# A change to a kernel

A Trainium2 kernel in raw Bass. Each change is traced through the code before it is run; then its result is given, and at the end why.

## The inputs

From the reference program:

~~~python
D_MODEL = 1024
BATCH = 1
SEQ = 512
DEPTH = 2
GRID_W = 64
CTX_LEN = 256
N_HEADS = 8
QK_NOPE = 64
QK_ROPE = 32
V_HEAD = 64
Q_LORA = 384
KV_LORA = 256
W_ATTN_IN = Q_LORA + KV_LORA + QK_ROPE
ATTN_SCALE = 1.0 / math.sqrt(QK_NOPE + QK_ROPE)
Q_BLOCK = 128
ROPE_THETA = 10000.0
FOURIER_GROUPS = 6
FOURIER_GROUP_W = 64
W_FOURIER = FOURIER_GROUPS * FOURIER_GROUP_W
SSM_GROUP_W = 16
SSM_GROUPS = 24
SSM_STATE = 64
W_SSM = SSM_GROUPS * SSM_GROUP_W
W_IN = W_ATTN_IN + W_FOURIER + W_SSM
N_BRANCH = 3
D_FF = 4 * D_MODEL
EPS = 1e-6
kernel_name = "hybrid_mla_fnet_s5_prefix_block"
~~~

The reference program's inputs, by name, type and shape:

~~~text
x: float32 [1, 512, 1024]
c: float32 [1, 1024]
ctx: float32 [1, 256, 1024]
c_ctx: float32 [1024]
ada_w: float32 [2, 1024, 6144]
ada_b: float32 [2, 6144]
ln1: float32 [2, 1024]
ln2: float32 [2, 1024]
w_in: float32 [2, 1024, 1440]
q_norm: float32 [2, 384]
w_uq: float32 [2, 384, 768]
kv_norm: float32 [2, 256]
w_ukv: float32 [2, 256, 1024]
ssm_a_re: float32 [2, 2, 24, 64]
ssm_a_im: float32 [2, 2, 24, 64]
ssm_log_step: float32 [2, 2, 24]
ssm_b_re: float32 [2, 2, 24, 64, 16]
ssm_b_im: float32 [2, 2, 24, 64, 16]
ssm_c_re: float32 [2, 2, 24, 16, 64]
ssm_c_im: float32 [2, 2, 24, 16, 64]
ssm_d: float32 [2, 384]
w_glu: float32 [2, 384, 384]
b_glu: float32 [2, 384]
w_br_attn: float32 [2, 512, 1024]
w_br_fourier: float32 [2, 384, 1024]
w_br_ssm: float32 [2, 384, 1024]
w_gate: float32 [2, 1024, 3072]
b_gate: float32 [2, 3072]
w_out: float32 [2, 1024, 1024]
w_mlp1: float32 [2, 1024, 4096]
w_mlp2: float32 [2, 4096, 1024]
final_norm: float32 [1024]
~~~

## The kernel

This version passes the check below. Parts that the changes do not touch are left out, as marked.

~~~python
from contextlib import ExitStack
import numpy as np
import concourse.bass as bass
from concourse import mybir
F32 = mybir.dt.float32
F32R = mybir.dt.float32r
ALU = mybir.AluOpType
ACT = mybir.ActivationFunctionType
AXX = mybir.AxisListType.X
P = 128
D = 1024
KD = D // P
LAT, CTX = 512, 256
TOK = LAT + CTX
DEPTH = 2
# ... lines 16 to 18 left out
KQ, KKV = QL // P, KVL // P
SCALE = 1.0 / float(np.sqrt(NOPE + ROPE))
GROUPS, GP, NS = 24, 16, 64
# ... lines 22 to 36 left out
N_IN, N_GATES, N_BRANCH, N_OUT, QUARTERS = 12, 24, 10, 8, 4
N_PAIRS = 4
GATES, BRANCHES = N_IN, N_IN + N_GATES + N_PAIRS
OUTS = BRANCHES + N_BRANCH
MLP = OUTS + N_OUT
N_TILES = MLP + QUARTERS * 16
ENDS = (2, 5, 9)
# ... lines 44 to 46 left out
    before, between = 16, 5 - (l == 0)
    gates = [("gate", k) for k in range(3 - 2 * l, N_GATES)]
    return (gates[:before - 1] + [("y", i) for i in range(3)] + gates[before - 1:before - 1 + between]
            + [("glu", o) for o in range(3)] + gates[before - 1 + between:]
            + [("key", 0), ("query", 0), ("query", 1)])
# ... lines 52 to 76 stand in the diff
IN_PAIRS = ((0, 1, 2, 3, 1, 2, 0, 1, 2, 0, 1, 0), (0, 1, 2, 3, 1, 2, 0, 1, 0, 2, 3, 1))
FIRST_GATE = (1, 3)
# ... lines 79 to 83 left out
def ada_tile(row, k):
    return (k // 4) * 8 + 4 * row + k % 4 if row < 2 else row * KD + k
FULL = 4
# ... lines 87 to 89 left out
EARLY = tuple(np.cumsum([0, 2 * KD, 4 * GROUPS, DEPTH * ADA_TILES, DEPTH * 2 * KD, P]).tolist())
class Signal:
    def __init__(self, sem, book):
        self.sem, self.book, self.new = sem, book, {}
        self.n, self.body, self.first = 0, None, 0
    def mark(self, key, by=1):
        self.n += by
        self.new[key] = (self.n, self.body)
        return by
    def at(self, key, turn=0):
        n, body = self.book.get(key, (1, None))
        if body is not None:
            n = turn * self.book["loop", body] + n
        return n
    def start_loop(self, name):
        self.body, self.first = name, self.n
# ... lines 106 to 110 left out
def build(nc, A, out, book):
    ctx = ExitStack()
    with ctx:
        BASE = 1152
        EXTRA, CONST = BASE, BASE + 15744
# ... lines 116 to 118 left out
        def at(name, off, shape, dt=F32):
            return nc.alloc_sbuf_tensor_at(name, shape, dt, offset=off)
# ... lines 121 to 135 left out
        ada_b = part(2).rearrange("p (l t) -> p l t", l=DEPTH)
        ln = part(3).rearrange("p (l w k) -> p l w k", l=DEPTH, w=2)
        ident = part(4)
        ones = const("ones", [P, P])
        rope = const("rope", [P, TOK])
        ada = const("ada", [P, DEPTH, ADA_TILES, 2])
# ... lines 142 to 153 left out
        root_h = const("root_h", [P, 2, 6])
# ... lines 155 to 159 left out
        def rest(name, off, shape, dt=F32):
# ... lines 161 to 199 left out
        mh = rest("mh", 0, [P, KD, TOK], F32R)
        ml = rest("ml", 24576, [P, KD, TOK], F32R)
# ... lines 202 to 215 left out
        diag_h = rest("diag_h", 107520, [P, TOK])
# ... lines 217 to 223 left out
        midh = rest("midh", 0, [P, KD, TOK], F32R)
        midl = rest("midl", 24576, [P, KD, TOK], F32R)
        mr = rest("mr", 73728, [P, 2, TOK])
        ms = rest("ms", 79872, [P, 2, TOK])
# ... lines 228 to 239 left out
        L0.bin = [rest(f"bin0{j}", o, [P, 2, SG, CH, GP]) for j, o in enumerate((67584, 71680, 39936, 44032))]
# ... lines 241 to 248 left out
        L1.bin = [rest(f"bin1{j}", W + 5120 * j, [P, 2, SG, CH, GP]) for j in range(2)]
# ... lines 250 to 263 left out
        dot_w = [at(f"dot_w{j}", EXTRA + 4096 * j, [P, D]) for j in range(DOT_SLOTS)]
        rows_first = rest("rows_first", 7168, [P, 2, 256])
        rows_mixer = at("rows_mixer", EXTRA + 12288, [P, 256])
        ps = ctx.enter_context(nc.psum_tensor("ps", [P, 4, 1024], F32))
# ... lines 268 to 277 left out
        def signal(name):
            signals.append(Signal(ctx.enter_context(nc.semaphore(name)), book.setdefault(name, {})))
# ... lines 280 to 286 left out
        ada_ready = signal("ada_ready")
# ... lines 288 to 290 left out
        w_used = signal("w_used")
# ... lines 292 to 294 left out
        vec_ready = signal("vec_ready")
        dot_used = signal("dot_used")
# ... lines 297 to 299 left out
        prep_act = signal("prep_act")
# ... lines 301 to 313 left out
        diag_ready = signal("diag_ready")
# ... lines 315 to 388 left out
        x_add = signal("x_add")
# ... lines 390 to 407 left out
        def product(pe, p, w, kts, xh, xl, n, first, last):
            ins = None
            for i, (kw, kx) in enumerate(kts):
                for j, (ww, xx) in enumerate(((whi, xh), (whi, xl), (wlo, xh))):
                    for h, a, b in halves_of(n):
                        ins = pe.matmul(bank(p, h, a, b), ww[:, w % W_SLOTS, kw * P:(kw + 1) * P],
                                        xx[:, kx, a:b], start=(first and i == 0 and j == 0),
                                        stop=(last and i == len(kts) - 1 and j == 2))
            return ins
# ... lines 417 to 426 left out
        def product_step(pe, p, w, k, xh, xl, n):
            return product(pe, p, w, [(k, k)], xh, xl, n, k == 0, k == KD - 1)
# ... lines 429 to 439 stand in the diff
            pe.wait_ge(w_split.sem, 2 * (t + 1))
        def half_spans(n):
            m = n // 2
            return ((0, 0, m, 0),), (((1, m, LAT, 0), (1, LAT, n, 1)) if n > LAT else ((1, m, n, 0),))
        def added(key, k, h=None):
            l, w = key
            what = (l, k) if w == 2 else (l - 1, "mlp", QUARTERS - 1, k)
            return what if h is None else (*what, h)
        def end_bank(key, n, k, h):
            l, w = key
            p, b = END_BANKS[l if w == 2 else l - 1][h][k - FULL]
# ... lines 451 to 563 left out
        def pe_turn(pe, i):
            _, rows, o = ada_home(i)
# ... lines 566 to 570 left out
        def act_rows(act, i):
            sums, rows, _ = ada_home(i)
            act.wait_ge(ada_used.sem, ada_used.at(8 * i + 7))
            if i in ADA_AFTER:
                act.wait_ge(ada_turned.sem, ada_turned.at(ADA_AFTER[i]))
            act.copy(rows, sums).then_inc(ada_row.sem, ada_row.mark(i))
        def dve_ada(dve, i):
            l, b = divmod(i, ADA_BLOCKS)
            o = ada_home(i)[2].rearrange("p (q j c) -> p q j c", q=2, c=2)
            dve.wait_ge(ada_turned.sem, ada_turned.at(i))
            dve.tensor_tensor(ada[:, l, 8 * b:8 * b + 8, :].rearrange("p (j q) c -> p q j c", q=2), o,
# ... lines 582 to 606 stand in the diff
                ada_ready.sem, ada_ready.mark("dots"))
            dve.wait_ge(ada_ready.sem, ada_ready.at("dots"))
# ... lines 609 to 611 left out
        def dve_gain(dve, l, w, k0, k1, n):
            r0 = ada_tile((1, 4)[w], k0)
            dve.scalar_tensor_tensor(gain[:, l, w, k0:k1, 0:n], ada[:, l, r0:r0 + k1 - k0, 0:n], 1.0,
                                     ln[:, l, w, k0:k1].unsqueeze(2).to_broadcast([P, k1 - k0, n]),
                                     ALU.add, ALU.mult).then_inc(ada_ready.sem, ada_ready.mark(("gain", l, w, k0)))
            dve.wait_ge(ada_ready.sem, ada_ready.at(("gain", l, w, k0)))
        def first_gain_constant(dve, i):
            k0 = 4 * i
            dve.scalar_tensor_tensor(gain[:, 0, 0, k0:k0 + 4], ada_b[:, 0, 8 * i + 4:8 * i + 8].unsqueeze(2).to_broadcast([P, 4, 2]),
                                     1.0, ln[:, 0, 0, k0:k0 + 4].unsqueeze(2).to_broadcast([P, 4, 2]),
                                     ALU.add, ALU.mult).then_inc(ada_ready.sem, ada_ready.mark(("constant", i)))
        def first_gain(dve, i):
# ... lines 624 to 626 left out
            dve.tensor_tensor(o, o, ln[:, 0, 0, k0:k0 + 4].rearrange("p (j q) -> p q j", q=2).unsqueeze(3).to_broadcast(
                [P, 2, 2, 2]), ALU.mult).then_inc(ada_ready.sem, ada_ready.mark(("scaled", i)))
            dve.wait_ge(ada_ready.sem, ada_ready.at(("scaled", i)))
# ... lines 630 to 644 stand in the diff
                    ins = pe.transpose(half_bank(l, h)[:, (2 * j + ri) * P:(2 * j + ri + 1) * P],
                                       s5[l].bin[c % len(s5[l].bin)][:, ri, 2 * (h % 2) + j].rearrange("p s q -> p (s q)"), ident[:, :])
            ins.then_inc(prep_pe.sem, prep_pe.mark((l, "bin", h)))
        def pe_kernels(pe, l, c):
            pe.wait_ge(prep_dve.sem, prep_dve.at((l, "out", c)))
            if l and c:
                pe.wait_ge(prep_act.sem, prep_act.at((l, "v", c - 1)))
            elif c >= 2:
                pe.wait_ge(prep_act.sem, prep_act.at((l, "v", c - 2)))
            o, cz = kernel_bank(l, c), s5[l].cz[c % len(s5[l].cz)]
            for d in range(2):
                for ri in range(2):
                    for j in range(SG):
                        ins = pe.matmul(o[32 * j:32 * j + GP, 112 - 112 * d:240 - 112 * d], s5[l].bbz[:, d, ri, SG * c + j, :],
                                        cz[:, ri, j, 2 * d:2 * d + CH, :].rearrange("p a b -> p (a b)"),
                                        start=(d == 0 and ri == 0), stop=(d == 1 and ri == 1), skip_group_check=True)
            ins.then_inc(prep_pe.sem, prep_pe.mark((l, "v", c)))
        def act_half(act, l, h):
            act.wait_ge(prep_pe.sem, prep_pe.at((l, "bin", h)))
            c = h // 2
            if l == 0:
                o = bint[:, 2 * h:2 * h + 2]
            else:
                if c and h % 2 == 0:
                    act.wait_ge(bin_stored.sem, bin_stored.at(c - 1))
                o = binT[:, 2 * (h % 2):2 * (h % 2) + 2]
            act.copy(o.rearrange("p g r s -> p (g r s)"), half_bank(l, h)).then_inc(
                prep_act.sem, prep_act.mark((l, "bin", h)))
            if l and h % 2:
                act.wait_ge(prep_act.sem, prep_act.at((l, "bin", h)))
                act.dma_start(bin_d[:, 1024 * c:1024 * c + 1024], binT[:].rearrange("p g r s -> p (g r s)")).then_inc(
                    bin_stored.sem, bin_stored.mark(c, 16))
        def act_kernels(act, l, c):
            u = c % 2
            act.wait_ge(prep_pe.sem, prep_pe.at((l, "v", c)))
            if c >= 2:
                act.wait_ge(v_stored[u].sem, v_stored[u].at((l, c - 2)))
            act.copy(s5[l].vsb[:, u, :], kernel_bank(l, c)).then_inc(prep_act.sem, prep_act.mark((l, "v", c)))
        def store_outputs(sp, l, c):
            u = c % len(s5[l].cz)
            sp.wait_ge(prep_dve.sem, prep_dve.at((l, "out", c)))
            sp.dma_start(cout_d[l].rearrange("p (r g s) -> p r g s", r=2, g=GROUPS)[:, :, SG * c:SG * c + SG, :],
                         s5[l].cz[u][:, :, :, 1:CH + 1, :].rearrange("p r g a b -> p r g (a b)")).then_inc(
                             c_stored[u].sem, c_stored[u].mark((l, c), 16))
        def store_kernels(sp, l, c):
            u = c % 2
            sp.wait_ge(prep_act.sem, prep_act.at((l, "v", c)))
            for j in range(SG):
                v = s5[l].vsb[32 * j:32 * j + GP, u, 0:P]
                window = bass.AP(v.tensor, v.offset, [v.ap[0], (GP, CH), (1, P)])
                sp.dma_start(toep_d[l].rearrange("(r p) g f -> p r g f", p=GP)[:, :, SG * c + j, :], window).then_inc(
                    v_stored[u].sem, v_stored[u].mark((l, c), 16))
# ... lines 697 to 716 left out
        def pe_layer(pe, l):
            n, ncl = (TOK, NC) if l == 0 else (LAT, NCL)
            t0 = l * N_TILES
            full = [(k, k) for k in range(KD)]
# ... lines 721 to 812 left out
                pe.wait_ge(prep_act.sem, prep_act.at((0, "bin", 11)))
# ... lines 814 to 932 left out
            order = slots(l)
# ... lines 934 to 970 left out
            def branch(seq):
# ... lines 972 to 984 left out
                first = ENDS[j] + 1 - len(xs)
# ... lines 986 to 998 left out
            for h2 in range(4):
# ... lines 1000 to 1012 left out
                def mix(g, third):
# ... lines 1014 to 1018 left out
                    for c in kb:
                        if c // 2 != third:
                            continue
                        for j in range(2):
                            ins = pe.matmul(ps[j * VH:(j + 1) * VH, 3, 256 * g:256 * g + 256],
                                            vv[:, c, j * VH:(j + 1) * VH], pts[pt_slot(l, h2, g)][:, j, c, :],
# ... lines 1025 to 1031 stand in the diff
                    pe.wait_ge(k_lo.sem, k_lo.at((l, 0, 1)))
                    scores(0)
# ... lines 1034 to 1041 left out
                for u, (j, b) in enumerate(units):
# ... lines 1043 to 1053 left out
                    if h2 == 0 and u == 0:
                        pe.wait_ge(v_act.sem, v_act.at((l, 0)))
# ... lines 1056 to 1062 stand in the diff
                            for s in (u - 3, u - 2):
                                pe_ada(pe, 8 * modulation + s)
                if h2 < 3:
                    project_q(h2 + 1, 0, range(2, KQ))
                    pe.wait_ge(pt_evac.sem, pt_evac.at((l, h2, len(units) - 1)))
                    project_k(h2 + 1)
                    pe.wait_ge(exp_ready.sem, exp_ready.at((l, h2, len(units) - 1)))
# ... lines 1070 to 1076 stand in the diff
                        mix(groups - 1, third)
# ... lines 1078 to 1095 stand in the diff
            for t in range(3, QUARTERS * 16 - 4):
                q, m = divmod(t, 16)
                p = mlp_pair(l, t)
                before = mlp_before(l, t)
                if before >= 0:
                    pq_, pm = divmod(before, 16)
                    if pm < KD:
                        pe.wait_ge(relu_ready.sem, relu_ready.at((l, pq_, pm)))
                    else:
                        pe.wait_ge(x_add.sem, x_add.at((l, "mlp", pq_, pm - KD)))
                wait_w(pe, base + t)
                if m < KD:
                    product(pe, p, base + t, full, hh, hl, n, True, True).then_inc(
                        w_used.sem, w_used.mark(base + t))
                elif m == KD:
                    for k in range(KD):
                        pe.wait_ge(midl_ready.sem, midl_ready.at((l, q, k)))
                        ins = product_step(pe, p, base + t, k, midh, midl, n)
                    ins.then_inc(w_used.sem, w_used.mark(base + t))
                elif m > KD:
# ... lines 1116 to 1129 stand in the diff
        @block.tensor
        def _(pe):
# ... lines 1132 to 1143 left out
        w_main = A["w_main"]
        n_all = DEPTH * N_TILES
        @block.sync
        def _(sp):
            def load_ada(step):
                w, slot = ada_slot(step)
                sp.dma_start(w[:], A["ada_w"][step]).then_inc(ada_full[slot].sem, ada_full[slot].mark(step, 16))
            def load_w(t):
                if t >= RAW_SLOTS:
                    sp.wait_ge(w_split.sem, 2 * (t - RAW_SLOTS + 1))
# ... lines 1154 to 1164 stand in the diff
                    x_part[j].sem, x_part[j].mark(0, 16))
            for step in range(2):
# ... lines 1167 to 1175 left out
                load_ada(step)
            for t in range(3, n_all):
# ... lines 1178 to 1187 stand in the diff
                    sp.wait_ge(w_used.sem, w_used.at(gate_tile(N_GATES - 1)))
                    for step in range(8 * ADA_FIRST, 8 * ADA_MIXER):
                        if step >= 8 * ADA_FIRST + 3:
                            sp.wait_ge(ada_used.sem, ada_used.at(step - 3))
                        load_ada(step)
                ahead = t - W_SLOTS - RAW_SLOTS
                if ahead == OUTS:
# ... lines 1195 to 1213 stand in the diff
                    sp.dma_start(out[:, k, 256 * h:256 * h + 256], xo[:, k, 256 * h:256 * h + 256]).then_inc(
                        out_stored.sem, out_stored.mark((k, h), 16))
            sp.wait_ge(out_stored.sem, out_stored.at((KD - 1, 1)))
        @block.gpsimd
        def _(pool):
            def split(t0, u, i):
                pool.wait_ge(raw_full[u % 2].sem, i * 32 + 16 * (u // 2 + 1))
                if t0:
                    pool.wait_ge(w_used.sem, i * 4 + (u - 3))
# ... lines 1223 to 1227 left out
                pool.tensor_scalar(whi[:, u, :], raw[:, u % 2, :], 1.0, 0.0, ALU.mult, ALU.add).then_inc(
# ... lines 1229 to 1237 left out
        def act_square(act, key, n, k, h=None):
            a, b = (0, n) if h is None else (h * (n // 2), (h + 1) * (n // 2))
            if key != (0, 1):
                act.wait_ge(x_add.sem, x_add.at(added(key, k, h)))
# ... lines 1242 to 1278 left out
        def act_hi_half(act, key, n, k, h):
            l, w = key
            at_ = ada_tile(0 if w == 1 else 3, k)
# ... lines 1282 to 1287 left out
        def act_hi(act, l, w, n, k):
            at_ = ada_tile(0 if w == 1 else 3, k)
# ... lines 1290 to 1298 left out
        def act_layer(act, l):
# ... lines 1300 to 1328 left out
            def square(j):
                src, m = (zkv[:, j], TOK) if j < KKV else (zq[:, j - KKV], n)
                act.activation(sq_s[:, j, 0:m], src[:, 0:m], ACT.Square).then_inc(sn_sq.sem, sn_sq.mark((l, j)))
            def square_high(j):
                src, m = (zkv[:, j], TOK) if j < KKV else (zq[:, j - KKV], n)
# ... lines 1334 to 1512 left out
            order = slots(l)
# ... lines 1514 to 1562 left out
            for h2 in range(4):
# ... lines 1564 to 1568 left out
                def exponent(u):
# ... lines 1570 to 1573 left out
                    act.activation(pr[:, u % 3, a:TOK], ps[:, u % 2, a:TOK], ACT.Exp,
                                                      bias=nmx[:, u % 4:u % 4 + 1], scale=1.0,
                                                      accum_out=sm[:, u % 4:u % 4 + 1]).then_inc(
# ... lines 1577 to 1581 left out
                for u, (j, b) in enumerate(units):
                    if u + 1 < len(units):
                        exponent(u + 1)
                    if h2 == 1 and u < 6:
                        hi, src = ((osh, osm), (ofh, of))[u // 3]
                        if u == 3:
                            act.wait_ge(fr_moved.sem, fr_moved.at(l))
                        act.copy(hi[:, u % 3, 0:n], src[:, u % 3, 0:n]).then_inc(os_hi.sem, os_hi.mark((l, u)))
# ... lines 1590 to 1592 left out
                    if u % 4 == 0 and groups * h2 + g >= 2:
                        before, done = divmod(groups * h2 + g - 2, groups)
                        act.wait_ge(pv_done.sem, pv_done.at((l, before, done)))
                    k0 = 0 if b < 4 else 4
# ... lines 1597 to 1603 stand in the diff
                if h2 == 3:
                    act.wait_ge(pv_done.sem, pv_done.at((l, 3, groups - 2)))
                    load_gates(1)
                    if l == 0:
                        act.wait_ge(ada_turned.sem, ada_turned.at(ADA_MIXER - 1))
# ... lines 1609 to 1617 left out
            act.dma_start(x[:, :, :], A["x_t"] if l == 0 else x_d).then_inc(x_in.sem, x_in.mark(("out", l), 16))
            for m in range(KD):
                act.wait_ge(m_ready.sem, m_ready.at((l, m)))
                act.mul(mh[:, m, 0:n], mf[:, m % 2, 0:n], 0.5).then_inc(msplit_h.sem, msplit_h.mark((l, m)))
# ... lines 1622 to 1627 left out
            for t in range(QUARTERS * 16):
                q, m = divmod(t, 16)
                if m < KD:
                    act.wait_ge(w_used.sem, w_used.at(base + t))
                    if m >= 2:
                        act.wait_ge(msq_ready.sem, msq_ready.at((l, q, m - 2)))
                    act.activation(halved(mr[:, m % 2, 0:n], n), pair(mlp_pair(l, t), n), ACT.Relu).then_inc(
                        relu_ready.sem, relu_ready.mark((l, q, m)))
                    act.wait_ge(relu_ready.sem, relu_ready.at((l, q, m)))
                    act.activation(midh[:, m, 0:n], mr[:, m % 2, 0:n], ACT.Square).then_inc(
                        midh_ready.sem, midh_ready.mark((l, q, m)))
                if l == 0:
                    if t == 1:
                        load_ab(act, 1)
# ... lines 1642 to 1655 stand in the diff
            act.dma_start(s5[l].abuf[:, 0:3, :], A["ssm_a"][l]).then_inc(prep_loaded.sem, prep_loaded.mark((l, "a"), 16))
            act.dma_start(s5[l].b_in[:], A["ssm_b"][l]).then_inc(prep_loaded.sem, prep_loaded.mark(l, 16))
        def load_c(act, l):
            act.dma_start(s5[l].c_in[:], A["ssm_c"][l]).then_inc(prep_c_loaded.sem, prep_c_loaded.mark(l, 16))
        @block.scalar
        def _(act):
            act.dma_start(early[:], A["early"]).then_inc(early_in.sem, early_in.mark(0, 16))
            act.wait_ge(ones_ready.sem, ones_ready.at(1))
            act.activation(sm[:, 0:1], eps_col[:, 0:1], ACT.Silu).then_inc(silu_ready.sem, silu_ready.mark("table"))
            act.wait_ge(early_in.sem, early_in.at(0))
            act.activation(svec[:, :, 0:2], cvec, ACT.Silu).then_inc(silu_ready.sem, silu_ready.mark(0))
# ... lines 1667 to 1676 left out
        def add_squares(dve, key, k, n, h=None):
            a, b = (0, n) if h is None else (h * (n // 2), (h + 1) * (n // 2))
            dve.wait_ge(sq_ready.sem, sq_ready.at((key, k) if h is None else (key, k, h)))
            if k > 1:
                dve.wait_ge(sq_used.sem, sq_used.at((key, k - 1) if h is None or k == FULL else (key, k - 1, h)))
            if k:
                dve.tensor_tensor(sqa[:, a:b], sqt[:, 0, a:b] if k == 1 else sqa[:, a:b], sqt[:, k % 2, a:b],
                                  ALU.add).then_inc(sq_used.sem, sq_used.mark((key, k) if h is None else (key, k, h)))
        def first_invert(dve):
# ... lines 1686 to 1689 left out
            shape = [P, TOK // P, P]
            dve.tensor_tensor(diag[:, :].rearrange("p (b t) -> p b t", t=P), ident[:, :].unsqueeze(1).to_broadcast(shape),
                              root[:, 0:TOK // 64:2].unsqueeze(2).to_broadcast(shape), ALU.mult).then_inc(
                                  diag_ready.sem, diag_ready.mark(key))
        def invert(dve, key, n, h):
            dve.wait_ge(rms_ready.sem, rms_ready.at((key, h)))
# ... lines 1696 to 1707 stand in the diff
                dve.wait_ge(rstd_spread.sem, rstd_spread.at((key, h)))
            if key == (DEPTH, 1):
# ... lines 1710 to 1715 left out
            for _, a, b, s in half_spans(n)[h]:
# ... lines 1717 to 1723 left out
        def low_half(dve, key, n, k, h):
# ... lines 1725 to 1728 left out
            at_ = ada_tile(0 if w == 1 else 3, k)
# ... lines 1730 to 1734 left out
        def residual_half(dve, key, n, k, h, w):
# ... lines 1736 to 1739 left out
            l, row = (key[0], 2) if key[1] == 2 else (key[0] - 1, 5)
# ... lines 1741 to 1771 left out
        def dve_norm(dve, l, w, n, first=0, last=KD):
            def lo(k):
                dve.wait_ge(hi_ready.sem, hi_ready.at((l, w, k)))
                at_ = ada_tile(0 if w == 1 else 3, k)
# ... lines 1776 to 1800 left out
        def dve_layer(dve, l):
            n, ncl = (TOK, NC) if l == 0 else (LAT, NCL)
            order = slots(l)
# ... lines 1804 to 1875 left out
                        scan.sem, scan.mark((l, c, "sum")))
                    dve.wait_ge(scan.sem, scan.at((l, c, "sum")))
# ... lines 1878 to 1889 left out
                        scan.sem, scan.mark((l, c, "sum")))
                    dve.wait_ge(scan.sem, scan.at((l, c, "sum")))
# ... lines 1892 to 1909 left out
            done = 0
            for j, c in enumerate(SCAN_LOW[l]):
                steps(done, c)
                square_low(j)
                done = c
# ... lines 1915 to 1999 left out
            for h2 in range(4):
# ... lines 2001 to 2033 left out
                else:
                    for i in range(3):
                        dve.wait_ge(os_hi.sem, os_hi.at((l, 3 + i)))
# ... lines 2037 to 2043 stand in the diff
                dve.tensor_tensor(oal[:, h2, 0:n], ps[:, 3, 0:n], oah[:, h2, 0:n].bitcast(F32),
                                                    ALU.subtract).then_inc(ol_ready.sem, ol_ready.mark((l, h2)))
            def split_low(m):
                dve.wait_ge(msplit_h.sem, msplit_h.at((l, m)))
                dve.scalar_tensor_tensor(ml[:, m, 0:n], mf[:, m % 2, 0:n], 0.5, mh[:, m, 0:n].bitcast(F32),
                                         ALU.mult, ALU.subtract).then_inc(msplit_l.sem, msplit_l.mark((l, m)))
            def branch_ready(m, j):
                b = 10 * m + ENDS[j]
                if b % 8 == 7:
                    dve.wait_ge(w_used.sem, w_used.at(l * N_TILES + BRANCHES + b // 8))
                else:
                    dve.wait_ge(br_done.sem, br_done.at((l, m, j)))
            for m in range(KD):
                dve.wait_ge(gl_in[m % 2].sem, gl_in[m % 2].at((l, m)))
                for j in range(3):
# ... lines 2059 to 2063 left out
                    dve.scalar_tensor_tensor(halved((acc, tmp, tmp)[j][:, 0:n], n), halved(gl[m % 2][:, j, 0:n], n), 1.0,
                                             pair(3 * m + j, n), ALU.add, ALU.mult).then_inc(
                                                 br_dve.sem, br_dve.mark((l, m, j)))
                    if j == 1:
                        dve.wait_ge(br_dve.sem, br_dve.at((l, m, 1)))
                        dve.tensor_tensor(acc[:, 0:n], acc[:, 0:n], tmp[:, 0:n], ALU.add).then_inc(
# ... lines 2070 to 2072 left out
                    if j == 2:
                        dve.wait_ge(br_dve.sem, br_dve.at((l, m, 2)))
                        dve.tensor_tensor(mf[:, m % 2, 0:n], acc[:, 0:n], tmp[:, 0:n], ALU.add).then_inc(
                            m_ready.sem, m_ready.mark((l, m)))
            split_low(KD - 1)
            def residual(m, p, row):
                for h, a, b, s in ((0, 0, 512, 0),) if n <= 512 else ((0, 0, 384, 0), (1, 384, 512, 0), (1, 512, 768, 1)):
                    c = 512 * h + a - 384 * h
                    ins = dve.scalar_tensor_tensor(x[:, m, a:b], ps[:, p % 4, c:c + b - a],
                                                   ada[:, l, ada_tile(row, m), s:s + 1],
                                                   x[:, m, a:b], ALU.mult, ALU.add)
                return ins
            dve.wait_ge(x_in.sem, x_in.at(("out", l)))
            for m in range(FULL):
                dve.wait_ge(w_used.sem, w_used.at(l * N_TILES + OUTS + m))
                residual(m, m % 3, 2).then_inc(x_add.sem, x_add.mark((l, m)))
                if m:
                    add_squares(dve, (l, 2), m - 1, n)
            dve_end(dve, (l, 2), n, l * N_TILES + OUTS + FULL)
            dve.wait_ge(lo_ready.sem, lo_ready.at((l, 2, KD - 1, 1)))
            base = l * N_TILES + MLP
            for t in range(QUARTERS * 16 - 4):
                q, m = divmod(t, 16)
                if m < KD:
# ... lines 2097 to 2107 stand in the diff
                    dve.wait_ge(w_used.sem, w_used.at(base + t))
                    residual(m, mlp_pair(l, t), 5).then_inc(x_add.sem, x_add.mark((l, "mlp", q, m)))
                    if q == QUARTERS - 1 and m:
                        add_squares(dve, (l + 1, 1), m - 1, n)
                if l == 0:
# ... lines 2113 to 2128 stand in the diff
            ins.then_inc(prep_dve.sem, prep_dve.mark(key))
            dve.wait_ge(prep_dve.sem, prep_dve.at(key))
        steps_done = [0]
        def tt(dve, o, a, b, op, key=None):
# ... lines 2133 to 2138 left out
        def stt(dve, o, a, c, b, op1, op2, key=None):
# ... lines 2140 to 2186 left out
        def doubled(dve, l, by):
            pw8, (t1, t2) = s5[l].pw8, s5[l].t_in
            src, dst, f = pw8[:, 1:1 + by], pw8[:, 1 + by:1 + 2 * by], pw8[:, by]
# ... lines 2190 to 2231 left out
        def wide(dve, mat, pows, g0, n_, o, t, negate, key):
            shape = [P, SG, n_, GP]
# ... lines 2234 to 2241 left out
                dve.wait_ge(prep_pe.sem, prep_pe.at((l, "bin", 2 * (c - turns) + 1)))
# ... lines 2243 to 2249 left out
                    dve.wait_ge(prep_pe.sem, prep_pe.at((l, "bin", 2 * S5_PARTS - 1)))
# ... lines 2251 to 2255 left out
        def _(dve):
# ... lines 2257 to 2274 left out
def lay_out(inp):
    f = np.ascontiguousarray
    a = {k: np.asarray(v) for k, v in inp.items()}
    L = DEPTH
    rows = np.concatenate([a["x"][0], a["ctx"][0]], 0)
    t = {"x_t": f(rows.T.reshape(KD, P, TOK).transpose(1, 0, 2))}
    def tiles(w):
        k, m = w.shape
        return w.reshape(k // P, P, m // P, P).transpose(2, 1, 0, 3).reshape(m // P, P, k)
    def cols(v):
        return np.moveaxis(v.reshape(*v.shape[:-1], -1, P), -1, 0)
# ... lines 2286 to 2292 stand in the diff
    t["b_gate"] = f(cols(a["b_gate"]))
    t["b_glu"] = f(cols(a["b_glu"]))
# ... lines 2295 to 2301 left out
    for l in range(L):
# ... lines 2303 to 2305 left out
        kr = np.concatenate([kr, kr[:, swap]], 1)
# ... lines 2307 to 2345 left out
        np.eye(P, dtype=np.float32))], 1))
# ... lines 2347 to 2373 left out
    for _ in range(2):
# ... lines 2375 to 2381 left out
~~~

## The check

Each version is built for the chip and then run in the instruction-level simulator with its race detector on. The run must end, and the outputs must be finite and agree with the reference within bounds. A version can fail by a data race, a semaphore race, a deadlock, NaN or inf, wrong values, a read of memory that it has not written, or a refusal by the build. The simulator fills memory that was never written with NaN and refuses most reads of bytes that still belong to an earlier tile.

## Change 1, to the kernel above

~~~diff
--- before.py
+++ after.py
@@ -52,25 +52,32 @@
 RAW_SLOTS, W_SLOTS = 2, 4
 ADA_TILES = 48
 ADA_BLOCKS = ADA_TILES // 8
-ADA_FIRST, ADA_MIXER = 2, ADA_BLOCKS
-ADA_AFTER = {3: 2, 4: 3, 5: 4}
+ADA_FIRST, ADA_MIXER = 2, ADA_BLOCKS - 1
+ADA_AFTER = {3: 2, 4: 3}
 DOT_SLOTS, DOT_AHEAD = 2, 6
-VECTOR_AT = 3
-def dots_of(t):
-    if t <= VECTOR_AT or t == SECOND_AT:
-        return 0
-    if t % 16 < 8:
-        return 0 if t in (22, 32, 38, 48) else 2 if t in (50, 52, 54) else 1
-    return 2 if t in (13, 14, 15, 56, 57, 58, 59) or 16 <= t < 48 and t % 2 and t != 45 else 1
-SECOND_AT = 46
-DOT_AT = tuple(t for t in range(64) for _ in range(dots_of(t)))[:64]
-assert DOT_AT[ADA_TILES - 1] < SECOND_AT < DOT_AT[ADA_TILES]
-DOTS = len(DOT_AT)
-assert DOTS == 64
-DOT_ITEMS = ("vector",) + tuple(range(ADA_TILES)) + ("second",) + tuple(range(ADA_TILES, DOTS))
+ROW5 = ADA_TILES - KD
+ROW5_FIRST = ADA_TILES
+IN_TABLES, OUT_TABLES = (24, 25, 27, 28, 30, 31), (40, 41, 43, 44, 46, 47)
+DOT_KINDS = ((0, 0, ROW5, KD, 2), (1, 0, ROW5, KD, 7), (1, 1, 0, 2 * KD, 11), (0, 1, 0, ADA_TILES, 20))
+VECTORS_AT = (2, 7, 19)
+def dot_plan():
+    items, c, t, free = [], None, 0, 0
+    for col, layer, first, n, start in DOT_KINDS:
+        if col != c:
+            items.append(("vector", col, VECTORS_AT[sum(i[0] == "vector" for i in items)]))
+            c = col
+        t, free = max(t, start), 0 if start > t else free
+        for a in range(first, first + n):
+            while free == 2 or t in IN_TABLES + OUT_TABLES:
+                t, free = t + 1, 0
+            items.append(("dot", col, t, layer, a))
+            free += 1
+    return items
+DOT_ITEMS = dot_plan()
+assert all(i[2] < QUARTERS * 16 - 6 for i in DOT_ITEMS)
 S5_PARTS = 6
 SG = GROUPS // S5_PARTS
-MLP_IN, MLP_OUT = 24, 40
+TABLE_LAG = 2
 FIRST_STORES = {15: (("out", 0), ("out", 1)), 16: (("out", 2), ("kernel", 0), ("kernel", 1)),
                 17: (("out", 3), ("out", 4), ("kernel", 2), ("kernel", 3)),
                 18: (("out", 5), ("kernel", 4), ("kernel", 5))}
@@ -429,11 +436,11 @@
         def mlp_pair(l, t):
             if l:
                 return t % 4
-            return t if t < 3 else (t - 3) % 2
+            return t if t < 4 else (t - 3) % 2
         def mlp_before(l, t):
             if l:
                 return t - 4
-            return t - 3 if t < 5 else t - 2
+            return (-1, 1, 0)[t - 3] if t < 6 else t - 2
         def pt_slot(l, h2, g):
             return ((TOK if l == 0 else LAT) // 256 * h2 + g + 1) % 2
         def wait_w(pe, t):
@@ -582,25 +589,30 @@
                               ada_b[:, l, 8 * b:8 * b + 8].rearrange("p (j q) -> p q j", q=2).unsqueeze(3).to_broadcast(
                                   [P, 2, 4, 2]), ALU.add).then_inc(ada_ready.sem, ada_ready.mark(i))
             dve.wait_ge(ada_ready.sem, ada_ready.at(i))
-        def act_vector(act, c):
-            i = DOT_ITEMS.index(("vector", "second")[c])
+        def act_vector(act, i):
+            _, c, t = DOT_ITEMS[i]
             act.wait_ge(dot_full[i % DOT_SLOTS].sem, dot_full[i % DOT_SLOTS].at(i))
-            if c:
-                act.wait_ge(dot_used.sem, dot_used.at(ADA_TILES - 1))
+            if i:
+                act.wait_ge(dot_used.sem, dot_used.at(i - 1))
             else:
                 act.wait_ge(relu_ready.sem, relu_ready.at((0, 0, 2)))
-            act.activation(ps[:, 2, :], dot_w[i % DOT_SLOTS][:, :], ACT.Silu).then_inc(vec_ready.sem, vec_ready.mark(c))
-        def dve_dot(dve, j):
-            i, (c, at_) = DOT_ITEMS.index(j), divmod(j, ADA_TILES)
-            if at_ == 0:
-                dve.wait_ge(vec_ready.sem, vec_ready.at(c))
+            act.activation(ps[:, 2, :], dot_w[i % DOT_SLOTS][:, :], ACT.Silu).then_inc(vec_ready.sem, vec_ready.mark(i))
+        def dve_dot(dve, i):
+            _, c, t, l, at_ = DOT_ITEMS[i]
+            if DOT_ITEMS[i - 1][0] == "vector":
+                dve.wait_ge(vec_ready.sem, vec_ready.at(i - 1))
             dve.wait_ge(dot_full[i % DOT_SLOTS].sem, dot_full[i % DOT_SLOTS].at(i))
             w = dot_w[i % DOT_SLOTS]
             dve.scalar_tensor_tensor(w[:, :], w[:, :], 1.0, ps[:, 2, :], ALU.mult, ALU.mult,
-                                     accum_out=ada[:, 1, at_, c:c + 1]).then_inc(dot_used.sem, dot_used.mark(j))
+                                     accum_out=ada[:, l, at_, c:c + 1]).then_inc(dot_used.sem, dot_used.mark(i))
+            if l == 0 and c and at_ % 2:
+                dve.wait_ge(dot_used.sem, dot_used.at(i))
+                dve.tensor_tensor(ada[:, 0, at_ - 1:at_ + 1, :], ada[:, 0, at_ - 1:at_ + 1, :],
+                                  ada_b[:, 0, at_ - 1:at_ + 1].unsqueeze(2).to_broadcast([P, 2, 2]), ALU.add).then_inc(
+                                      ada_ready.sem, ada_ready.mark(("row", at_)))
         def dve_dots_done(dve):
-            dve.wait_ge(dot_used.sem, dot_used.at(DOTS - 1))
-            two = DOTS - ADA_TILES
+            dve.wait_ge(dot_used.sem, dot_used.at(len(DOT_ITEMS) - 1))
+            two = 2 * KD
             dve.tensor_tensor(ada[:, 1, 0:two, :], ada[:, 1, 0:two, :],
                               ada_b[:, 1, 0:two].unsqueeze(2).to_broadcast([P, two, 2]), ALU.add)
             dve.tensor_tensor(ada[:, 1, two:, 0], ada[:, 1, two:, 0], ada_b[:, 1, two:], ALU.add).then_inc(
@@ -630,15 +642,13 @@
             dve.tensor_tensor(g, o, g, ALU.add).then_inc(ada_ready.sem, ada_ready.mark(("gain", 0, 0, k0)))
             dve.wait_ge(ada_ready.sem, ada_ready.at(("gain", 0, 0, k0)))
         def half_bank(l, h):
-            return ps[:, 3, 512:1024] if l else ps[:, 3, 512 * (h % 2):512 * (h % 2) + 512]
+            return ps[:, 3, 512 * (h % 2):512 * (h % 2) + 512]
         def kernel_bank(l, c):
             return ps[:, 3, 512:752] if l else ps[:, 2 if c < 2 else 3, 512 * (c % 2):512 * (c % 2) + 240]
         def pe_half(pe, l, h):
             c = h // 2
             pe.wait_ge(prep_dve.sem, prep_dve.at((l, "bin", c)))
-            if l and h:
-                pe.wait_ge(prep_act.sem, prep_act.at((l, "bin", h - 1)))
-            elif h >= 2:
+            if h >= 2:
                 pe.wait_ge(prep_act.sem, prep_act.at((l, "bin", h - 2)))
             for j in range(2):
                 for ri in range(2):
@@ -1025,7 +1035,7 @@
                                             start=(c == kb[0]), stop=(c == 5))
                     if third == 2:
                         ins.then_inc(pv_done.sem, pv_done.mark((l, h2, g)))
-                modulation = ADA_FIRST + h2 if l == 0 else None
+                modulation = ADA_FIRST + h2 if l == 0 and h2 < 3 else None
                 if h2 == 0:
                     pe.wait_ge(g_ready.sem, g_ready.at((l, N_GATES - 1)))
                     pe.wait_ge(kr_split.sem, kr_split.at((l, 4)))
@@ -1056,7 +1066,7 @@
                     for c in kb:
                         ins = pe.transpose(ps[:, 2, c * P:c * P + P], pr[:, u % 3, c * P:c * P + P], ident[:, :])
                     ins.then_inc(pt_done.sem, pt_done.mark((l, h2, u)))
-                    if l == 0 and 2 <= u < 10:
+                    if modulation and 2 <= u < 10:
                         if u == 2:
                             pe.wait_ge(v_act.sem, v_act.at((l, h2)))
                         if u % 2:
@@ -1070,7 +1080,7 @@
                     project_q(h2 + 1, 1)
                 else:
                     branch(0)
-                if l == 0:
+                if modulation:
                     pe_turn(pe, modulation)
                 for third in range(3):
                     if third == 2 or groups == 2:
@@ -1078,18 +1088,20 @@
             for seq in range(1, 3 * KD):
                 branch(seq)
             w = t0 + OUTS
-            for m in range(3):
+            for m in range(2):
                 wait_w(pe, w + m)
             pe.wait_ge(br_dve.sem, br_dve.at((l, KD - 1, 1)))
             for k in range(KD):
                 pe.wait_ge(msplit_l.sem, msplit_l.at((l, k)))
-                for m in range(3):
+                for m in range(2):
                     ins = product_step(pe, m, w + m, k, mh, ml, n)
                     if k == KD - 1:
                         ins.then_inc(w_used.sem, w_used.mark(w + m))
-            wait_w(pe, w + 3)
-            pe.wait_ge(x_add.sem, x_add.at((l, 0)))
-            product(pe, 0, w + 3, full, mh, ml, n, True, True).then_inc(w_used.sem, w_used.mark(w + 3))
+            for m in range(2, FULL):
+                wait_w(pe, w + m)
+                if m == 3:
+                    pe.wait_ge(x_add.sem, x_add.at((l, 0)))
+                product(pe, m % 3, w + m, full, mh, ml, n, True, True).then_inc(w_used.sem, w_used.mark(w + m))
             pe_end(pe, (l, 2), n, w + FULL, mh, ml)
             base = t0 + MLP
             pe_start(pe, (l, 2), n, base)
@@ -1116,14 +1128,16 @@
                     product(pe, p, base + t, full, midh, midl, n, True, True).then_inc(
                         w_used.sem, w_used.mark(base + t))
                 if l == 0:
-                    if MLP_IN <= t < MLP_IN + 2 * S5_PARTS:
-                        pe_half(pe, 1, t - MLP_IN)
-                    if t == MLP_OUT:
-                        pe.wait_ge(prep_act.sem, prep_act.at((1, "bin", 2 * S5_PARTS - 1)))
-                    if MLP_OUT <= t < MLP_OUT + 2 * S5_PARTS and (t - MLP_OUT) % 2 == 0:
-                        pe_kernels(pe, 1, (t - MLP_OUT) // 2)
+                    for c in range(S5_PARTS):
+                        if t == IN_TABLES[c] + TABLE_LAG:
+                            pe_half(pe, 1, 2 * c)
+                            pe_half(pe, 1, 2 * c + 1)
+                        if t == OUT_TABLES[c] + TABLE_LAG:
+                            if c == 0:
+                                pe.wait_ge(prep_act.sem, prep_act.at((1, "bin", 2 * S5_PARTS - 1)))
+                            pe_kernels(pe, 1, c)
             if l == 0:
-                pe.wait_ge(dot_used.sem, dot_used.at(DOTS - 1))
+                pe.wait_ge(dot_used.sem, dot_used.at(len(DOT_ITEMS) - 1))
                 pe.wait_ge(prep_act.sem, prep_act.at((1, "v", S5_PARTS - 1)))
             pe_end(pe, (l + 1, 1), n, base + QUARTERS * 16 - 4, midh, midl)
         block = ctx.enter_context(nc.Block())
@@ -1154,11 +1168,11 @@
                 sp.dma_start(raw[:, t % RAW_SLOTS, :], w_main[t]).then_inc(raw_full[t % RAW_SLOTS].sem, 16)
             def load_dot(i):
                 u, item = i % DOT_SLOTS, DOT_ITEMS[i]
-                if item in ("vector", "second"):
-                    v = A["c_rows"][int(item == "second")]
+                if item[0] == "vector":
+                    v = A["c_rows"][item[1]]
                     src = bass.AP(v.tensor, v.offset, [(0, P), (1, D)])
                 else:
-                    src = A["ada_dot"][item % ADA_TILES]
+                    src = A["ada_dot"][ROW5_FIRST + item[4] - ROW5 if item[3] == 0 else item[4]]
                 sp.dma_start(dot_w[u][:], src).then_inc(dot_full[u].sem, dot_full[u].mark(i, 16))
             for j in range(4):
                 sp.dma_start(x[:, 2 * j:2 * j + 2, :], A["x_t"][:, 2 * j:2 * j + 2, :]).then_inc(
@@ -1178,10 +1192,10 @@
                 load_w(t)
                 for what, c in FIRST_STORES.get(t, ()):
                     (store_outputs if what == "out" else store_kernels)(sp, 0, c)
-                late = t - (MLP + MLP_OUT + 6)
-                if 0 <= late < 2 * S5_PARTS and late % 2 == 0:
-                    store_outputs(sp, 1, late // 2)
-                    store_kernels(sp, 1, late // 2)
+                for c in range(S5_PARTS):
+                    if t == MLP + OUT_TABLES[c] + TABLE_LAG + 6:
+                        store_outputs(sp, 1, c)
+                        store_kernels(sp, 1, c)
                 if t == BRANCHES + RAW_SLOTS - 1:
                     for u in range(3):
                         sp.wait_ge(g_stored[u].sem, g_stored[u].at((0, N_GATES - 3 + u)))
@@ -1195,19 +1209,14 @@
                     sp.wait_ge(br_dve.sem, br_dve.at((0, KD - 1, 2)))
                     for i in range(DOT_SLOTS):
                         load_dot(i)
-                tile = t - MLP - DOT_AHEAD
-                if tile == VECTOR_AT:
-                    sp.wait_ge(vec_ready.sem, vec_ready.at(0))
-                    load_dot(DOT_SLOTS)
-                if tile == SECOND_AT:
-                    sp.wait_ge(vec_ready.sem, vec_ready.at(1))
-                    load_dot(DOT_ITEMS.index("second") + DOT_SLOTS)
-                if 0 <= tile < QUARTERS * 16:
-                    for j in range(DOTS):
-                        i = DOT_ITEMS.index(j) + DOT_SLOTS
-                        if DOT_AT[j] == tile and i < len(DOT_ITEMS):
-                            sp.wait_ge(dot_used.sem, dot_used.at(j))
-                            load_dot(i)
+                for i in range(DOT_SLOTS, len(DOT_ITEMS)):
+                    done = DOT_ITEMS[i - DOT_SLOTS]
+                    if t - MLP - DOT_AHEAD == done[2]:
+                        if done[0] == "vector":
+                            sp.wait_ge(vec_ready.sem, vec_ready.at(i - DOT_SLOTS))
+                        else:
+                            sp.wait_ge(dot_used.sem, dot_used.at(i - DOT_SLOTS))
+                        load_dot(i)
             for h in range(2):
                 for k in range(KD):
                     sp.wait_ge(fin_ready.sem, fin_ready.at((k, h)))
@@ -1597,7 +1606,7 @@
                     act.copy(pts[pt_slot(l, h2, g)][:, j, k0:6, q0:q0 + P],
                                               ps[:, 2, k0 * P:TOK].rearrange("p (k q) -> p k q", q=P)).then_inc(
                                                   pt_evac.sem, pt_evac.mark((l, h2, u)))
-                    if l == 0 and u == 10:
+                    if l == 0 and h2 < 3 and u == 10:
                         act_rows(act, ADA_FIRST + h2)
                     if h2 == 3 and l and u == 1:
                         load_gates(0)
@@ -1642,14 +1651,15 @@
                         load_c(act, 1)
                     if t == KD:
                         exponents(act, 1)
-                    if t == VECTOR_AT:
-                        act_vector(act, 0)
-                    if t == SECOND_AT:
-                        act_vector(act, 1)
-                    if MLP_IN <= t < MLP_IN + 2 * S5_PARTS:
-                        act_half(act, 1, t - MLP_IN)
-                    if MLP_OUT <= t < MLP_OUT + 2 * S5_PARTS and (t - MLP_OUT) % 2 == 0:
-                        act_kernels(act, 1, (t - MLP_OUT) // 2)
+                    for i, item in enumerate(DOT_ITEMS):
+                        if item[0] == "vector" and item[2] == t:
+                            act_vector(act, i)
+                    for c in range(S5_PARTS):
+                        if t == IN_TABLES[c] + TABLE_LAG:
+                            act_half(act, 1, 2 * c)
+                            act_half(act, 1, 2 * c + 1)
+                        if t == OUT_TABLES[c] + TABLE_LAG:
+                            act_kernels(act, 1, c)
             act.wait_ge(msq_ready.sem, msq_ready.at((l, QUARTERS - 1, KD - 1)))
             act.wait_ge(midh_ready.sem, midh_ready.at((l, QUARTERS - 1, KD - 1)))
         def load_ab(act, l):
@@ -1696,12 +1706,10 @@
             r = root_h[:, h, 0:n // 128]
             dve.reciprocal(r, r).then_inc(rstd_ready.sem, rstd_ready.mark((key, h)))
             dve.wait_ge(rstd_ready.sem, rstd_ready.at((key, h)))
-            shape = [P, n // (2 * P), P]
-            a = h * (n // 2)
-            dve.tensor_tensor(diag_h[:, a:a + n // 2].rearrange("p (b t) -> p b t", t=P),
-                              ident[:, :].unsqueeze(1).to_broadcast(shape),
-                              root_h[:, h, 0:n // 128:2].unsqueeze(2).to_broadcast(shape), ALU.mult).then_inc(
-                                  diag_ready.sem, diag_ready.mark((key, h)))
+            for b in range(n // (2 * P)):
+                c = h * (n // 2) + b * P
+                ins = dve.tensor_scalar(diag_h[:, c:c + P], ident[:, :], root_h[:, h, 2 * b:2 * b + 1], None, ALU.mult)
+            ins.then_inc(diag_ready.sem, diag_ready.mark((key, h)))
         def normalised(dve, key, n, k, h):
             l, w = key
             if k == 0:
@@ -2037,7 +2045,7 @@
                         dve.tensor_tensor(ofl[:, i, 0:n], of[:, i, 0:n], ofh[:, i, 0:n].bitcast(F32),
                                           ALU.subtract).then_inc(os_lo.sem, os_lo.mark((l, 3 + i)))
                 dve.wait_ge(oh_ready.sem, oh_ready.at((l, h2)))
-                if l == 0:
+                if l == 0 and h2 < 3:
                     dve_ada(dve, ADA_FIRST + h2)
                     if h2 == 2:
                         dve_gain(dve, 0, 1, 0, KD, 2)
@@ -2097,11 +2105,12 @@
                     dve.wait_ge(relu_ready.sem, relu_ready.at((l, q, m)))
                     if m >= 2:
                         dve.wait_ge(midl_ready.sem, midl_ready.at((l, q, m - 2)))
-                    dve.tensor_tensor(ms[:, m % 2, 0:n], mr[:, m % 2, 0:n], mr[:, m % 2, 0:n], ALU.mult).then_inc(
+                    sq = ps[:, m % 2, 512:512 + n] if l else ms[:, m % 2, 0:n]
+                    dve.tensor_tensor(sq, mr[:, m % 2, 0:n], mr[:, m % 2, 0:n], ALU.mult).then_inc(
                         msq_ready.sem, msq_ready.mark((l, q, m)))
                     dve.wait_ge(msq_ready.sem, msq_ready.at((l, q, m)))
                     dve.wait_ge(midh_ready.sem, midh_ready.at((l, q, m)))
-                    dve.tensor_tensor(midl[:, m, 0:n], ms[:, m % 2, 0:n], midh[:, m, 0:n].bitcast(F32),
+                    dve.tensor_tensor(midl[:, m, 0:n], sq, midh[:, m, 0:n].bitcast(F32),
                                       ALU.subtract).then_inc(midl_ready.sem, midl_ready.mark((l, q, m)))
                 else:
                     m -= KD
@@ -2113,16 +2122,16 @@
                     if KD <= t < KD + 5:
                         (coefficients, powers, inverses, input_weights, table_rows)[t - KD](dve, 1)
                     for c in range(S5_PARTS):
-                        if t == MLP_IN - 2 + 2 * c:
+                        if t == IN_TABLES[c]:
                             input_tables(dve, 1, c)
-                        if t == MLP_OUT - 2 + 2 * c:
+                        if t == OUT_TABLES[c]:
                             if c == 0:
                                 spread_inputs(dve, 1)
                             output_tables(dve, 1, c)
-                    for j in range(DOTS):
-                        if DOT_AT[j] == t:
-                            dve_dot(dve, j)
-                    if t == DOT_AT[-1] + 1:
+                    for i, item in enumerate(DOT_ITEMS):
+                        if item[0] == "dot" and item[2] == t:
+                            dve_dot(dve, i)
+                    if t == DOT_ITEMS[-1][2] + 1:
                         dve_dots_done(dve)
             dve_end(dve, (l + 1, 1), n, base + QUARTERS * 16 - 4)
         def do(dve, ins, key):
@@ -2286,7 +2295,8 @@
     order = np.argsort([ada_tile(r, k) for r in range(6) for k in range(KD)])
     aw = a["ada_w"].reshape(L, KD, P, ADA_TILES, P)[:, :, :, order].reshape(L, KD, P, ADA_BLOCKS, D)
     t["ada_w"] = f(aw[0].transpose(2, 0, 1, 3).reshape(ADA_TILES, P, D))
-    t["ada_dot"] = f(a["ada_w"][1].T.reshape(ADA_TILES, P, D)[order])
+    dots = [a["ada_w"][l].T.reshape(ADA_TILES, P, D)[order] for l in range(L)]
+    t["ada_dot"] = f(np.concatenate([dots[1], dots[0][ROW5:]]))
     t["c_rows"] = f(np.stack([a["c"][0], a["c_ctx"]]))
     t["fnorm"] = f(cols(a["final_norm"]))
     t["qkn"] = f(np.concatenate([cols(a["q_norm"]), cols(a["kv_norm"])], -1))
~~~

### Trace

1. The diff, in its own order.
 - Constants: `ADA_MIXER` becomes 5, `ADA_AFTER` loses key 5, `DOT_ITEMS` comes from `dot_plan()`, and table times become `IN_TABLES`/`OUT_TABLES` with `TABLE_LAG` 2.
 - `mlp_pair`/`mlp_before`: layer 0 tile 3 moves to PSUM pair 3.
 - `act_vector`, `dve_dot`, `dve_dots_done`: dots now also write `ada[:, 0, 40:48, :]`, with a bias add that increments `ada_ready`.
 - `half_bank`/`pe_half`: layer 1 alternates banks 6 and 7.
 - Attention: modulation blocks only for h2 0 to 2 (PE, ACT, DVE).
 - Out projection: two interleaved tiles, then tiles 2 and 3.
 - PE, SP and ACT loops: new times for tables, stores, vectors and dot loads.
 - `invert`: one `tensor_scalar` per 128 columns of `diag_h`.
 - MLP square: layer 1 uses `ps[:, m % 2, 512:512 + n]`.
 - `lay_out`: `ada_dot` gains eight layer 0 tiles.

2. `dot_plan()` by hand. Item 0 is vector column 0 at t=2. Items 1 to 8 are layer 0 column 0 tiles 40 to 47, at t=2,2,3,3,4,4,5,5. Item 9 is vector column 1 at 7. Items 10 to 17 are layer 0 column 1 tiles 40 to 47, at t=7,7,8,8,9,9,10,10. Items 18 to 33 are layer 1 column 1, at t=11 to 18. Item 34 is vector column 0 at 19. The last 48 dots need 24 times: 20 to 23, 26, 29, 32 to 39, 42, 45, 48 to 55. The last time is 55, below 58, so the assertion holds. `dve_dots_done` runs at 56, inside the 60 trips.

3. Can SP and the dots wait on each other? The first two loads are items 0 and 1. Item 2 loads at tile MLP+8 after `vec_ready.at(0)`; ACT makes that at t=2 after its own relu, whose weights were loaded earlier. Item 9 (slot 1) loads after item 7's dot at t=5. ACT at t=7 waits `dot_used.at(8)`, made at DVE t=5. Item 11 loads after item 9's vector. Item 34 waits for item 33, at t=18. Each SP wait concerns work six tiles behind the weights already issued, so no cycle forms.

4. Is `ps[:, 2, :]` free for the Silu at t=2? Tile 2 is its last PE output before that, and `act.wait_ge(relu_ready.sem, relu_ready.at((0, 0, 2)))` follows ACT's read of it. Later vectors wait for the last dot that reads the pair. Tiles 3 to 59 use pair 3 once, then pairs 1 and 0.

5. Pairs of layer 0: t=3 pair 3, t=4 pair 1 (before 1), t=5 pair 0 (before 0), t=6 pair 1 (before 4). These match `(-1, 1, 0)[t - 3]` and `t - 2`. Pair 3 at t=3 has no wait of its own; the earlier tiles need the normalised halves. The end and statistics banks are in lines left out, so the bank's last reader cannot be named. Tables first enter pair 3 at t=26, long after PE needed `midl_ready` for k=3, which follows that relu.

6. Layer 1 tables: h=0 writes bank 6, h=1 bank 7, h=2 waits `prep_act` for h=0. ACT issues both halves in the same order. `binT` reuse is held by `bin_stored.at(c - 1)`. Kernels in bank 7 start at t=42 after `prep_act` for bin 11, and each c waits for v of c-1. No overlap is left.

7. Out projection: m=2 writes pair 2. Its last branch reader is 3*7+1=22, pair 2, whose DVE read is covered by `br_dve.at((l, KD - 1, 1))`. m=3 writes pair 0 after `x_add.at((l, 0))`. The low halves were waited for in the k loop.

8. Does row 5 of layer 0 arrive before its reader? The old block 5 was turned at h2=3 and added in `dve_ada`, which ended in `dve.wait_ge(ada_ready.sem, ada_ready.at(i))`. That wait left with the block. The new writer is the `tensor_tensor` marked `("row", at_)`, and nothing printed waits for that key.

9. DVE around t=7 and 8, layer 0. At t=7: square and `midl` for m=7, then item 10 (tile 40, no add), then item 11 (tile 41): a wait for its own `dot_used`, then the add over `ada[:, 0, 40:42, :]`. It is the last DVE instruction of the trip; `dve_dots_done` and the tables do not fall on 7. At t=8: `m -= KD` gives 0, then `dve.wait_ge(w_used.sem, w_used.at(base + t))`, then `residual(0, mlp_pair(0, 8), 5)`. That reads `ada[:, 0, 40, 0:1]` and column 1 as pointer scalars.

10. Does the `w_used` wait order the add by another road? PE marks base+8 after `midl_ready.at((0, 0, k))`, k to 7. The DVE increment for k=7 is on the `midl` subtraction, before both dots and the add. `mlp_before(0, 8)` is 6, a relu. ACT's marks at t≤7 follow no row add, and `vec_ready` 9 precedes the dots. So PE can complete tile 8 with the add unfinished, and no path reaches DVE from the add.

11. Is queue order on DVE enough? The Trainium skill's VectorE page says the drain between Vector ops does not make a same-engine read-after-write safe; a per-partition scalar just written is read stale without a semaphore or an intervening op. Here a bare wait on an already reachable value stands between them, not an engine op. The kernel's other such chains (`rstd_ready`, `msq_ready`, `br_dve`) wait explicitly.

12. Later tiles: at t=8 item 13 is followed by `dve.wait_ge(dot_used.sem, dot_used.at(i))`. DVE is a strict FIFO, and this later completion stands behind the add for 40:42. Hence tile 41 at t=9 is covered; tile 42 is read at t=10 after t=9's wait. For the add of 46:48 at t=10, the reader is t=14, with own waits such as those on the layer 1 preparation between. Only tile 40 at t=8 is exposed.

13. Remaining places. `ada_dot[48 + at_ - 40]` picks tiles 40 to 47 of layer 0, matching `dots[0][ROW5:]`. `tensor_scalar` in `invert` reads `root_h` after `rstd_ready`, and its last increment covers the earlier blocks. The layer 1 square writes fp32 banks 1 and 3, with one PSUM input in the subtraction, which is legal; layer 1 products use the first bank of each pair with n=512. Reuse at m≥2 waits for `midl_ready` of m-2. End-bank use there is left out.

14. Weighing: data values and build rules look sound, and no deadlock shows. The unordered write of `ada[:, 0, 40:42, :]` followed by the scalar read at t=8 exists on every schedule, since no increment links them. The forecast is that the race detector reports it; pair 3 at t=3 and the layer 1 squares are lesser, unseen risks of the same class.

Verdict before the run: it fails with a data race (chance of passing: 14 in 100).

### Result

The version failed with a data race.

~~~text
RaceCondition: Single-core race (core 0)
READ(ada_52) without proper synchronization with prior op WRITE(ada_52) which is DVE instruction #897, but this READ is only synchronized with DVE instructions through #896.
Prior Instruction I-17361 : DVE TensorTensor wait:S[dot_used]>=10 out=[dt.float32@ada_52_set+80:[[192, 128], [1, 4]]] in=[dt.float32@ada_52_set+80:[[192, 128], [1, 4]], dt.float32@early_49_set+152:[[368, 128], [1, 2], [0, 2]]] op=AluOpType.add  update:S[ada_ready]++1
Current Instruction I-17363 : DVE TensorScalarPtr wait:S[w_used]>=67 out=[dt.float32@x_124_set:[[6144, 128], [1, 384]]] in=[dt.float32@ps_set+1024:[[4096, 128], [1, 384]], dt.float32@ada_52_set+80:[[192, 128], [1, 1]], dt.float32@x_124_set:[[6144, 128], [1, 384]]] op0=AluOpType.mult reverse0=False op1=AluOpType.add reverse1=False apply_transpose=False is_tensor_scalar_addr=False is_scalar_tensor_tensor=True is_tensor_tensor_scan=False negate_second_output=False 
~~~

## Trying a fix

Steps 8 to 11 found it. I-17361 (#897, `dot_used` >= 10) is item 11's row add at offset 80, tiles 40 and 41. I-17363, `residual(0, ...)`, waits only for `w_used` >= 67 and is synchronized through #896. A wait after every row add supplies the missing order.

~~~diff
--- before.py
+++ after.py
@@ -611,4 +611,5 @@
                                   ada_b[:, 0, at_ - 1:at_ + 1].unsqueeze(2).to_broadcast([P, 2, 2]), ALU.add).then_inc(
                                       ada_ready.sem, ada_ready.mark(("row", at_)))
+                dve.wait_ge(ada_ready.sem, ada_ready.at(("row", at_)))
         def dve_dots_done(dve):
             dve.wait_ge(dot_used.sem, dot_used.at(len(DOT_ITEMS) - 1))
~~~

DVE now waits for each of the four row adds before any later read of row 5, so the residuals of layer 0 are ordered. The add is already issued when its wait begins and needs nothing later, so no deadlock arises, and no count changes. The risk left is a hidden fault: pair 3 at t=3, the layer 1 squares in banks 1 and 3, or end banks in left-out lines. These weigh less than the repair. Chance of passing: 77 in 100.

The patched version passed the check.

The pass confirms that a wait directly after the row add cures the fault; the patched version was not run on a chip. It keeps the whole change. The waits at tiles 43 and 45 repeat order that the `dot_used` waits of items 15 and 17 give the reads of those rows. No other printed place shows the slip.

## Why change 1 failed

The rule that decides the case: a read-after-write between two Vector instructions needs a wait or an explicit drain, and queue order is not enough; the Trainium skill's VectorE page warns that the drain between Vector ops does not make it safe. Before the change, the wait at the end of `dve_ada` protected row 5. A chip could be harmed where the `w_used` wait is already met when DVE reaches it: the page measured a just-written per-partition scalar, read by the next Vector op without a semaphore, as stale. This pair on a chip: not run.

The trace in hindsight. The forecast before the run was right. Steps 9 and 10 decided it, and both hold: the add is the last DVE work of t=7, and the `w_used` wait of t=8 does not follow it. Step 12's limit to tile 40 is not tested by the patched version, which waits after each of the four row adds.

Step 5 (first use of pair 3 at t=3) and part of step 13 (end banks, layer 1 product halves) rest on left-out lines. The patched version keeps both places, and its simulator run reported no race there; the chip is not settled by that.

To carry over. When a block that ended in a wait on its own result is replaced by an inline add, find for each later read a wait or an explicit drain that orders it after the add, such as a wait for the new semaphore key, or one for a later completion on the same queue, as step 12 finds for the other rows. Check above all the next instruction on the same Vector queue that reads the result as a per-partition scalar.
